# A change to a kernel

A Trainium2 kernel in raw Bass. Each change is traced through the code before it is run; then its result is given, and at the end why.

## The inputs

From the reference program:

~~~python
D_MODEL = 1024
BATCH = 1
SEQ = 256
DEPTH = 2
GRID_W = 64
CTX_LEN = 256
EPS = 1e-6
N_BRANCH = 3
F32 = jnp.float32
CONV_DIM = 512
CONV_WIDTH = 31
GLA_HEADS = 4
GLA_DK = 64
GLA_DV = 128
GLA_RANK = 16
GLA_GATE_NORM = 16.0
GLA_CHUNK = 64
GLA_QK = GLA_HEADS * GLA_DK
GLA_V = GLA_HEADS * GLA_DV
ROPE_BASE = 10000.0
NA_HEADS = 8
NA_HD = 64
NA_DIM = NA_HEADS * NA_HD
NA_KH = 8
NA_KW = 16
NA_QR = 8
NA_QC = 16
PEER_HEADS = 8
PEER_NKEYS = 128
PEER_EXPERTS = PEER_NKEYS * PEER_NKEYS
PEER_TOPK = 16
PEER_DKEY = 256
PEER_CHUNK = 128
IN_SPLITS = (2 * CONV_DIM, GLA_QK, GLA_QK, GLA_V, GLA_V, 2 * GLA_RANK, NA_DIM, NA_DIM, NA_DIM, N_BRANCH * D_MODEL)
IN_DIM = sum(IN_SPLITS)
kernel_name = 'hybrid_conv_gla_natten_peer_dit'
_drawn_inputs = setup_inputs
def setup_inputs(seed: int = 0) -> dict:
    key = jax.random.key(seed)
    ks = iter(jax.random.split(key, 40))
    D = D_MODEL
    L = DEPTH
    def nrm(shape, scale):
        return jax.random.normal(next(ks), shape, jnp.float32) * scale
    return {
        'x': nrm((BATCH, SEQ, D), 1.0),
        'c': nrm((BATCH, D), 1.0),
        'ctx': nrm((BATCH, CTX_LEN, D), 1.0),
        'c_ctx': nrm((D,), 1.0),
        'w_mod': nrm((L, D, 6 * D), 0.5 * D ** -0.5),
        'b_mod': nrm((L, 6 * D), 0.02),
        'norm1_g': 1.0 + nrm((L, D), 0.05),
        'norm2_g': 1.0 + nrm((L, D), 0.05),
        'w_in': nrm((L, D, IN_DIM), D ** -0.5),
        'b_gate': nrm((L, N_BRANCH * D), 0.02),
        'conv_w': nrm((L, CONV_WIDTH, CONV_DIM), CONV_WIDTH ** -0.5),
        'conv_b': nrm((L, CONV_DIM), 0.02),
        'conv_ln_g': 1.0 + nrm((L, CONV_DIM), 0.05),
        'conv_ln_b': nrm((L, CONV_DIM), 0.02),
        'w_conv_o': nrm((L, CONV_DIM, D), CONV_DIM ** -0.5),
        'gla_wa2': nrm((L, 2, GLA_RANK, GLA_QK), GLA_RANK ** -0.5),
        'gla_ba': nrm((L, 2, GLA_QK), 0.1),
        'gla_norm_g': 1.0 + nrm((L, GLA_V), 0.05),
        'w_gla_o': nrm((L, GLA_V, D), GLA_V ** -0.5),
        'na_rpb': nrm((L, NA_HEADS, 2 * NA_KH - 1, 2 * NA_KW - 1), 0.1),
        'w_na_o': nrm((L, NA_DIM, D), NA_DIM ** -0.5),
        'w_out': nrm((L, D, D), D ** -0.5),
        'peer_wq': nrm((L, D, PEER_HEADS * PEER_DKEY), D ** -0.5),
        'peer_keys': nrm((L, PEER_HEADS, 2, PEER_NKEYS, PEER_DKEY // 2), (PEER_DKEY // 2) ** -0.5),
        'peer_u': nrm((L, PEER_EXPERTS, D), D ** -0.5),
        'peer_v': nrm((L, PEER_EXPERTS, D), 1.0),
        'final_g': 1.0 + nrm((D,), 0.05),
    }
def setup_inputs(seed=0):
    import zlib
    import numpy as np
    out = dict(_drawn_inputs(seed))
    spreads = {}
    factors = {'b_gate': 4.209, 'conv_ln_b': 3.514, 'na_rpb': 5.467}
    for name, (base, spread) in spreads.items():
        noise = np.random.default_rng([zlib.crc32(name.encode()), seed]).standard_normal(out[name].shape)
        drawn = base * np.exp(spread * noise) if base else spread * noise
        out[name] = jnp.asarray(drawn.astype(out[name].dtype))
    for name, factor in factors.items():
        out[name] = (out[name] * factor).astype(out[name].dtype)
    return out
~~~

## The kernel

This version passes the check below. Parts that the changes do not touch are left out, as marked.

~~~python
from contextlib import ExitStack
import numpy as np
import concourse.bass as bass
from concourse import mybir
F32 = mybir.dt.float32
F32R = mybir.dt.float32r
U32 = mybir.dt.uint32
ALU = mybir.AluOpType
ACT = mybir.ActivationFunctionType
AX = mybir.AxisListType
P = 128
D = 1024
KC = D // P
S = 256
NT = 2 * S
DEPTH = 2
EPS = 1e-6
GRID_W = 64
CONV, TAPS = 512, 31
HALO = TAPS // 2
CT = CONV // P
GH, GDK, GDV, GR = 4, 64, 128, 16
CH = 64
NCH = NT // CH
GATE_NORM = 16.0
NH, NHD = 8, 64
# ... lines 27 to 29 left out
ET = NKEYS
RING = 8
SPLIT = 3
ONEHOTS = 4
NEG = -3.0e38
PARAMS = {}
# ... lines 36 to 38 left out
    PARAMS[_name] = (_at, _at + _n)
    _at += _n
NPARAM = _at
T_GLU, T_G, T_NQ, T_Q, T_K, T_NK = 0, 8, 12, 16, 18, 20
CHANNEL_TILES = 24
class Count:
    def __init__(self, sem):
        self.sem, self.base, self.made = sem, 0, 0
    def at(self, n):
        return self.base + n
    def link(self, eng, ins):
        ins.then_inc(self.sem, 1)
        self.made += 1
        eng.wait_ge(self.sem, self.base + self.made)
    def close(self):
        self.base, self.made = self.base + self.made, 0
def build_program(nc, A, out, debug=None):
    ctx = ExitStack()
    with ctx:
# ... lines 58 to 62 left out
        def count(name):
            counts.append(Count(sem(name)))
            return counts[-1]
# ... lines 66 to 73 left out
        ring = slab[:, 0:RING * D].rearrange("p (b c) -> p b c", b=RING)
# ... lines 75 to 81 left out
        par = sb("par", [P, DEPTH, NPARAM])
        mods = sb("mods", [P, DEPTH, 48, 2])
        scale1 = sb("scale1", [P, KC, 2])
        cond = sb("cond", [P, KC, 2])
        ident = sb("ident", [P, P])
        ones = sb("ones", [P, P])
        iota = sb("iota", [P, P])
        eps_col = sb("eps_col", [P, 1])
# ... lines 90 to 92 left out
        arena = sb("arena", [P, ET * S])
        def halves_at(name, n, at):
            return nc.alloc_sbuf_tensor_at(name, [P, n, NT], F32R, offset=arena_at + 4 * at)
        psum = ctx.enter_context(nc.psum_tensor("psum", [P, 8, 512], F32))
        def carve(at, n):
            return arena[:, at:at + n]
# ... lines 99 to 101 left out
        conv = carve(16384, 2048).rearrange("p (n t) -> p n t", n=CT)
        o_t = carve(18432, 2048).rearrange("p (n t) -> p n t", n=GH)
        na_t = carve(20480, 2048).rearrange("p (n t) -> p n t", n=4)
        work = 22528
# ... lines 106 to 113 stand in the diff
            return carve(at, n * NT).rearrange("p (n t) -> p n t", n=n)
        f_q, f_k = (tiles(work), tiles(0)), (tiles(work + 1024), tiles(1024))
        f_qe, f_ke = (tiles(work + 2048), tiles(20480)), (tiles(work + 3072), tiles(work + 8640))
# ... lines 117 to 122 left out
        w_a = carve(work + 7744, 256).rearrange("p (k c) -> p k c", k=KC)
        wa2 = carve(work + 8000, 512).rearrange("p (z c) -> p z c", z=2)
        rope = carve(work + 8512, 512).rearrange("p (n t) -> p n t", n=2)
        swap = carve(work + 9024, 128)
        resets = carve(work + 9152, 512)
# ... lines 128 to 141 left out
        mod_row = arena[0:2, work:work + 6 * D]
# ... lines 143 to 157 left out
        hot = carve(17408, 2048).rearrange("p (h k c) -> p h k c", h=PH, k=PK)
# ... lines 159 to 164 stand in the diff
        stage_in = count("stage_input_landed")
        pe_done = count("pe_group_done")
        act_done = count("act_step_done")
        dve_done = count("dve_step_done")
# ... lines 169 to 181 left out
        onehots_made = count("onehots_made")
        columns_made = count("column_onehots_by_act")
        distance_made = count("column_distances_by_act")
# ... lines 185 to 190 stand in the diff
        na_biased = count("na_bias_added")
        na_inverted = count("na_sum_inverted")
        na_exped = count("na_exponentials_made")
# ... lines 194 to 201 left out
        ring_rounds = [0]
        raw_loads = [0] * SPLIT
        def first_blocks(sp, src, after=None):
            for n in range(SPLIT):
                if after is not None:
                    last = max(m for m in range(after) if m % SPLIT == n)
                    sp.wait_ge(lo_made.sem, lo_made.at(last + 1))
                sp.dma_start(raw[n], src[n]).then_inc(raw_landed[n], 16)
        def load_blocks(sp, src, n_blocks):
            def load(n, slot, value):
                sp.wait_ge(lo_made.sem, value)
                sp.dma_start(raw[slot], src[n]).then_inc(raw_landed[slot], 16)
# ... lines 214 to 243 left out
        def col(l, name, i):
            a = PARAMS[name][0] + i
            return par[:, l, a:a + 1]
        def start():
            block = nc.Block()
            with block as block:
                @block.sync
                def _(sp):
                    sp.dma_start(xT[:], A["x"]).then_inc(par_in.sem, 16)
                    sp.dma_start(par[:], A["params"]).then_inc(par_in.sem, 16)
                    sp.dma_start(cond[:], A["cond"]).then_inc(par_in.sem, 16)
                    sp.dma_start(ident[:], A["ident"]).then_inc(par_in.sem, 16)
                    sp.dma_start(iota[:], A["iota"]).then_inc(par_in.sem, 16)
                @block.vector
                def _(dve):
                    nc.vector.memset(ones[:], 1.0)
                    nc.vector.memset(eps_col[:], EPS)
                @block.scalar
# ... lines 262 to 324 stand in the diff
            nt = ns * S
            cols = slice(streams[0] * S, streams[0] * S + nt)
            mod = mods[:, l]
            sh, sc = (0, 8) if which == 0 else (24, 32)
            g0, g1 = PARAMS["norm1" if which == 0 else "norm2"]
            with nc.Block() as block:
                @block.sync
                def _(sp):
                    if next_weights is not None:
                        first_blocks(sp, next_weights)
                @block.scalar
                def _(act):
# ... lines 337 to 339 left out
                    nc.scalar.activation(nrs[:, 0:nt], psum[:, 0, 0:nt], ACT.Sqrt, bias=eps_col[:],
                                         scale=1.0 / D).then_inc(act_done.sem, 1)
# ... lines 342 to 350 left out
                def _(pe):
                    for k in range(KC):
                        pe.wait_ge(act_done.sem, act_done.at(k + 1))
                        mm = nc.tensor.matmul(psum[:, 0, 0:nt], ones[:], nsq[:, k, 0:nt], start=(k == 0), stop=(k == KC - 1))
                    mm.then_inc(pe_done.sem, 1)
                    pe_done.made += 1
                @block.vector
                def _(dve):
# ... lines 359 to 370 left out
                    for k in range(KC):
                        dve.wait_ge(act_done.sem, act_done.at(KC + 1 + (ns + 1) * (k + 1)))
                        nc.vector.tensor_tensor(to_lo[:, k, 0:nt], to[:, k, 0:nt], to_hi[:, k, 0:nt].bitcast(F32),
                                                ALU.subtract).then_inc(dve_done.sem, 1)
                    dve_done.made += KC * ns + KC
            end_stage()
        def projection_and_conv(l, nt):
            ns = nt // S
            n_blocks = 32
            first_conv = 8
# ... lines 381 to 387 stand in the diff
                return n + 1 if n < 8 else 8 + (n >= 11) + (n >= 15) + max(0, n - 15)
            with nc.Block() as block:
# ... lines 390 to 396 stand in the diff
                        pe.wait_ge(lo_made.sem, lo_made.at(n + 1))
                        if 8 <= n < 16:
                            if n == 12:
                                pe.wait_ge(tile_act.sem, tile_act.at(evacuations(11)))
# ... lines 401 to 407 left out
                        else:
                            c = tile_of(n)
                            if c >= SPLIT:
                                back = n - SPLIT if n < 8 or n >= 16 + SPLIT else n - 8 - SPLIT
                                pe.wait_ge(tile_act.sem, tile_act.at(evacuations(back)))
                            width = nt if c < T_K else NT
                            for k in range(KC):
# ... lines 415 to 431 stand in the diff
                        hi(act, n)
                    for n in range(n_blocks):
                        if n < 8 or n >= 16:
                            c = tile_of(n)
                            width = nt if c < T_K else NT
                            act.wait_ge(split_used.sem, split_used.at(n + 1))
                            func = ACT.Sigmoid if 4 <= n < 8 else ACT.Copy
                            scale = NHD ** -0.5 if T_NQ <= c < T_Q else 1.0
                            nc.scalar.activation(proj[:, c, 0:width], psum[:, c % SPLIT, 0:width], func,
                                                 scale=scale).then_inc(tile_act.sem, 1)
                        elif n in (11, 15):
                            act.wait_ge(split_used.sem, split_used.at(n + 1))
                            nc.scalar.copy(v_tok if n == 11 else nv_tok, psum[:, 4:8, :]).then_inc(tile_act.sem, 1)
# ... lines 445 to 461 stand in the diff
                        dve.wait_ge(tile_act.sem, tile_act.at(evacuations(4 + c)))
                        dve.wait_ge(dve_done.sem, dve_done.at(1))
                        nc.vector.tensor_tensor(
                            upad[:, c, 0:ns, HALO:HALO + S], proj[:, T_GLU + c, 0:nt].rearrange("p (s t) -> p s t", s=ns),
                            proj[:, T_GLU + 4 + c, 0:nt].rearrange("p (s t) -> p s t", s=ns), ALU.mult).then_inc(dve_done.sem, 1)
# ... lines 467 to 481 left out
                    for n in range(n_blocks):
# ... lines 483 to 486 left out
                        if n >= first_conv:
                            for _ in range(6 if nt == NT else 10):
                                if taps < TAPS * CT:
                                    tap(taps)
                                    taps += 1
# ... lines 492 to 525 stand in the diff
                                                  start=(k == 0), stop=(k == KC - 1))
                        mm.then_inc(pe_done.sem, 1)
                    for i in range(4):
                        nc.tensor.matmul(psum[:, 6 + i // 2, (i % 2) * S:(i % 2) * S + S], swap, proj[:, T_Q + i, 0:S],
                                         start=True, stop=True).then_inc(pe_done.sem, 1)
                    for z in range(2):
                        pe.wait_ge(act_done.sem, act_done.at(z + 1))
                        for n in range(2):
                            mm = nc.tensor.matmul(psum[:, 2 + 2 * z + n, :], wa2[0:GR, z, n * P:n * P + P], a_t[0:GR, z, :],
# ... lines 535 to 540 stand in the diff
                        act.wait_ge(pe_done.sem, pe_done.at(z + 1))
                        nc.scalar.copy(a_t[0:GR, z, :], psum[0:GR, z, :]).then_inc(act_done.sem, 1)
                    act.wait_ge(pe_done.sem, pe_done.at(8))
# ... lines 544 to 558 stand in the diff
                        dve_done.link(dve, nc.vector.tensor_tensor(tmp, psum[:, 6 + i // 2, (i % 2) * S:(i % 2) * S + S],
# ... lines 560 to 565 stand in the diff
                    dve.wait_ge(act_done.sem, act_done.at(8))
                    dve_done.link(dve, nc.vector.scalar_tensor_tensor(out=decay, in0=decay, scalar=0.0, in1=runsum,
                                                                      op0=ALU.min, op1=ALU.subtract))
                    for i in range(4):
# ... lines 570 to 577 stand in the diff
            w = nt // P
            def chunks(x):
                return x.rearrange("p n (c i) -> p (n c) i", i=CH)
            with nc.Block() as block:
                @block.vector
                def _(dve):
# ... lines 584 to 586 left out
                    for z in range(2):
                        nc.vector.tensor_tensor(chunks(f_q[z]), bc[z], bc[z][:, :, mid[z]:mid[z] + 1].to_broadcast(n),
                                                ALU.subtract).then_inc(gla_dve[z].sem, 1)
                        nc.vector.tensor_tensor(chunks(f_ke[z]), bc[z][:, :, end[z]:end[z] + 1].to_broadcast(n), bc[z],
                                                ALU.subtract).then_inc(gla_dve[z].sem, 1)
                    for z in range(2):
                        dve.wait_ge(gla_act[z].sem, gla_act[z].at(2))
                        nc.vector.tensor_tensor(f_ke[z], f_ke[z], k, ALU.mult).then_inc(gla_dve[z].sem, 1)
                        nc.vector.tensor_tensor(f_k[z], f_k[z], k, ALU.mult).then_inc(gla_dve[z].sem, 1)
                        for j, f in ((3, f_q[z]), (4, f_qe[z])):
                            dve.wait_ge(gla_act[z].sem, gla_act[z].at(j))
# ... lines 598 to 603 stand in the diff
                            nc.vector.tensor_copy(ke_tok[z][:, :, n * P:n * P + P],
                                                  psum[:, 4 * z + 2 + n, :].rearrange("p (t c) -> p t c", t=4)).then_inc(gla_dve[z].sem, 1)
                @block.scalar
                def _(act):
                    s = 1.0 / GATE_NORM
                    for z in range(2):
                        act.wait_ge(gla_dve[z].sem, gla_dve[z].at(2))
                        nc.scalar.activation(f_k[z], f_q[z], ACT.Exp, scale=-s).then_inc(gla_act[z].sem, 1)
                        nc.scalar.activation(f_ke[z], f_ke[z], ACT.Exp, scale=s).then_inc(gla_act[z].sem, 1)
                        act.wait_ge(gla_act[z].sem, gla_act[z].at(1))
# ... lines 614 to 619 stand in the diff
                            nc.scalar.copy(attm[z][:, 0:w, i::2, :], psum[:, 4 * z + i, :].rearrange(
                                "p (t h i) -> p t h i", t=4, h=2)[:, 0:w]).then_inc(gla_act[z].sem, 1)
                @block.gpsimd
                def _(pool):
# ... lines 624 to 630 left out
# ... lines 631 to 637 stand in the diff
                                mm = nc.tensor.transpose(psum[:, 4 * z + 2 + n, tt * P:tt * P + P],
                                                         f_ke[z][:, n, tt * P:tt * P + P], ident[:])
                            mm.then_inc(gla_pe[z].sem, 1)
                        pe.wait_ge(gla_dve[z].sem, gla_dve[z].at(5))
                        for i in range(2):
                            for c in range(nt // CH):
                                for n in range(2):
                                    rows = slice(i * GDK, i * GDK + GDK)
# ... lines 646 to 650 left out
            for z in range(2):
# ... lines 652 to 657 stand in the diff
            shown = [[c < nt // CH for c in o] for o in order]
            before = [[sum(4 + x[j] for j in range(n)) for n in range(NCH + 1)] for x in shown]
            groups = [[sum(1 + x[j] for j in range(n)) for n in range(NCH + 1)] for x in shown]
# ... lines 661 to 666 stand in the diff
                    for n in range(NCH):
                        for z in range(2):
                            c = order[z][n]
                            tt, half = c // 2, slice((c % 2) * CH, (c % 2) * CH + CH)
                            if n >= 2:
                                pe.wait_ge(gla_dve[z].sem, gla_dve[z].at(before[z][n - 1]))
                            for h in range(GH):
                                rows = slice((h % 2) * GDK, (h % 2) * GDK + GDK)
# ... lines 675 to 725 left out
                def _(act):
                    nc.scalar.activation(osq, o, ACT.Square).then_inc(act_done.sem, 1)
                    nc.scalar.activation(g, g, ACT.Silu).then_inc(act_done.sem, 1)
                    act.wait_ge(pe_done.sem, pe_done.at(1))
                    nc.scalar.activation(ors, psum[:, 0:4, 0:nt], ACT.Sqrt, bias=eps_col[:],
                                         scale=1.0 / GDV).then_inc(act_done.sem, 1)
                    act_done.made += 3
                @block.tensor
                def _(pe):
                    pe.wait_ge(act_done.sem, act_done.at(1))
                    for h in range(GH):
                        mm = nc.tensor.matmul(psum[:, h, 0:nt], ones[:], osq[:, h, :], start=True, stop=True)
                    mm.then_inc(pe_done.sem, 1)
                    pe_done.made += 1
                @block.vector
                def _(dve):
                    dve.wait_ge(act_done.sem, act_done.at(3))
                    dve_done.link(dve, nc.vector.reciprocal(ors, ors))
                    dve_done.link(dve, nc.vector.tensor_tensor(ors, ors, g, ALU.mult))
                    for h in range(GH):
                        nc.vector.scalar_tensor_tensor(out=o[:, h, :], in0=o[:, h, :], scalar=col(l, "gla_g", h),
                                                       in1=ors[:, h, :], op0=ALU.mult, op1=ALU.mult).then_inc(dve_done.sem, 1)
                    dve_done.made += GH
# ... lines 749 to 874 left out
                def _(sp):
                    load_blocks(sp, A["w_merge"][l], n_blocks)
                    first_blocks(sp, A["w_out"][l], after=n_blocks)
# ... lines 878 to 949 left out
                def _(sp):
                    load_blocks(sp, A["w_out"][l], KC)
                    first_blocks(sp, A["w_query"][l], after=KC)
# ... lines 953 to 962 left out
                def _(act):
                    hi(act, 0)
                    for k in range(KC):
                        nc.scalar.copy(mg_hi[:, k, 0:nt], merged[:, k, 0:nt]).then_inc(act_done.sem, 1)
                    act_done.made += KC
                    for n in range(1, KC):
                        hi(act, n)
# ... lines 970 to 984 left out
        def top16(dve, rows):
# ... lines 986 to 1001 left out
            dve_done.made += 5 * len(rows)
# ... lines 1003 to 1019 stand in the diff
# ... lines 1020 to 1028 left out
                    for n in range(n_blocks):
# ... lines 1030 to 1034 left out
                        mm.then_inc(split_used.sem, 1)
                        if n == 1:
                            pe.wait_ge(stage_in.sem, stage_in.at(16))
                            scores(0)
# ... lines 1039 to 1046 stand in the diff
                        lo(pool, n)
                @block.scalar
                def _(act):
# ... lines 1050 to 1055 left out
                    for n in range(n_blocks):
                        act.wait_ge(split_used.sem, split_used.at(n + 1))
                        nc.scalar.copy(qry[:, n, :], psum[:, n % 4, 0:S]).then_inc(query_out.sem, 1)
                        if n + SPLIT < n_blocks:
                            hi(act, n + SPLIT)
# ... lines 1061 to 1068 stand in the diff
                @block.vector
                def _(dve):
                    full = [P, PH, PK, PK]
                    for h in range(PH + 1):
                        rows = []
# ... lines 1074 to 1103 left out
                    dve.sem_inc(picks_made.sem, 1)
                    dve.wait_ge(act_done.sem, act_done.at(1))
                    dve_done.link(dve, nc.vector.tensor_reduce(
                        gsum[:, 0, :], picked[:, 2].rearrange("p t (h k) -> p (t h) k", h=PH), AX.X, ALU.add))
                    dve_done.link(dve, nc.vector.reciprocal(gsum[:, 1, :], gsum[:, 0, :]))
# ... lines 1109 to 1118 stand in the diff
            picks_made.made += 1
            end_stream(n_blocks)
            with nc.Block() as block:
                @block.tensor
                def _(pe):
                    for n in range(3):
                        for tt in range(2):
                            mm = nc.tensor.transpose(psum[:, n, tt * P:tt * P + P], picked[:, n, tt, :], ident[:])
                        mm.then_inc(pe_done.sem, 1)
                    pe_done.made += 3
                @block.vector
                def _(dve):
                    for n in range(3):
                        dve.wait_ge(pe_done.sem, pe_done.at(n + 1))
                        nc.vector.tensor_copy(sel_t[:, n, :], psum[:, n, 0:S])
            end_stage()
        def peer_gates(l):
            rounds = S // 4 // ONEHOTS
# ... lines 1137 to 1139 left out
                def _(sp):
                    first_blocks(sp, A["w_expert"][l])
# ... lines 1142 to 1236 left out
                def _(sp):
                    load_blocks(sp, A["w_expert"][l], n_blocks)
# ... lines 1239 to 1257 left out
                    def one(r, b):
                        up(r, b)
                        i = tile_at(r, b)
                        if i is None or i >= 2:
                            down(r, b - 2, first=(i == 2))
# ... lines 1263 to 1327 left out
                def _(act):
                    for k in range(KC):
                        nc.scalar.activation(nsq[:, k, 0:S], xT[:, k, 0:S], ACT.Square).then_inc(act_done.sem, 1)
                    act.wait_ge(pe_done.sem, pe_done.at(1))
                    nc.scalar.activation(nrs[:, 0:S], psum[:, 0, 0:S], ACT.Sqrt, bias=eps_col[:],
                                         scale=1.0 / D).then_inc(act_done.sem, 1)
                    act_done.made += KC + 1
                @block.tensor
                def _(pe):
                    for k in range(KC):
                        pe.wait_ge(act_done.sem, act_done.at(k + 1))
                        mm = nc.tensor.matmul(psum[:, 0, 0:S], ones[:], nsq[:, k, 0:S], start=(k == 0), stop=(k == KC - 1))
                    mm.then_inc(pe_done.sem, 1)
                    pe_done.made += 1
                @block.vector
                def _(dve):
                    dve.wait_ge(act_done.sem, act_done.at(KC + 1))
                    dve_done.link(dve, nc.vector.reciprocal(nrs[:, 0:S], nrs[:, 0:S]))
                    for k in range(KC):
                        nc.vector.scalar_tensor_tensor(out=hT[:, k, 0:S], in0=xT[:, k, 0:S], scalar=par[:, 0, g0 + k:g0 + k + 1],
                                                       in1=nrs[:, 0:S], op0=ALU.mult, op1=ALU.mult).then_inc(dve_done.sem, 1)
                    dve_done.made += KC
                @block.sync
                def _(sp):
                    sp.wait_ge(dve_done.sem, dve_done.at(1 + KC))
                    sp.dma_start(out, hT[:, :, 0:S]).then_inc(out_done.sem, 16)
                    sp.wait_ge(out_done.sem, out_done.at(16))
                    out_done.made += 16
            end_stage()
        def dump(name, ap):
            if debug and name in debug:
                with nc.Block() as block:
                    @block.sync
                    def _(sp):
                        sp.dma_start(debug[name], ap).then_inc(out_done.sem, 16)
                        sp.wait_ge(out_done.sem, out_done.at(16))
# ... lines 1364 to 1370 stand in the diff
            if l == 0:
                dump("h", hT[:])
# ... lines 1373 to 1380 stand in the diff
            if l == 0:
                dump("conv", conv)
# ... lines 1383 to 1420 left out
    at = np.cumsum([0, 1024, 256, 256, 512, 512, 32, 512, 512, 512, 3072]).tolist()
# ... lines 1422 to 1447 left out
    swap = np.zeros((P, P), np.float32)
    swap[np.arange(1, P, 2), np.arange(0, P, 2)] = -1.0
    swap[np.arange(0, P, 2), np.arange(1, P, 2)] = 1.0
# ... lines 1451 to 1462 left out
    A = {n: nc.dram_tensor(f"in_{n}", a.shape, mybir.dt.from_np(a.dtype), kind="ExternalInput").ap() for n, a in arrays.items()}
# ... lines 1464 to 1468 left out
~~~

## The check

Each version is built for the chip and then run in the instruction-level simulator with its race detector on. The run must end, and the outputs must be finite and agree with the reference within bounds. A version can fail by a data race, a semaphore race, a deadlock, NaN or inf, wrong values, a read of memory that it has not written, or a refusal by the build. The simulator fills memory that was never written with NaN and refuses most reads of bytes that still belong to an earlier tile. The race detector takes semaphore waits and drains, with what follows from them, as order. Queue order serves between TensorE's matmuls and transposes, except in the row-tile case below; on another engine it does not order a compute instruction's write after an earlier compute instruction's read, whatever the distance. It also counts as data races, when nothing orders them, two engines on one PSUM bank and 32-partition quadrant, reads included; two matmuls from different row tiles of one tiling mode into one bank and quadrant; and two Pool instructions in which different Q7 cores both read or both write the same 16 partitions, the cores being counted from each operand's start partition. A wait on an engine's compute instruction covers its earlier compute instructions. Most reads of SBUF or PSUM bytes last written under another tensor's name are refused, padding included.

## Change 1, to the kernel above

~~~diff
--- before.py
+++ after.py
@@ -106,8 +106,9 @@
         ph_hi, ph_lo = halves_at("ph_hi", KC, 18432), halves_at("ph_lo", KC, 18432 + 4096)
         work_conv = 26624
         upad = carve(work_conv, CT * 2 * (S + 2 * HALO)).rearrange("p (n s t) -> p n s t", n=CT, s=2)
-        sq = carve(work_conv + 2304, 2048).rearrange("p (n t) -> p n t", n=CT)
-        stat = carve(work_conv + 4352, 1024).rearrange("p (n t) -> p n t", n=2)
+        sq = carve(20480, 2048).rearrange("p (n t) -> p n t", n=CT)
+        MOD_ROWS = 18432
+        stat = carve(19456, 1024).rearrange("p (n t) -> p n t", n=2)
         decay = carve(0, 2048).rearrange("p (n t) -> p n t", n=4)
         runsum = carve(2048, 2048).rearrange("p (n t) -> p n t", n=4)
         def tiles(at, n=2):
@@ -159,6 +160,8 @@
         picked = carve(19456, 768).rearrange("p (n t u) -> p n t u", n=3, t=2)
         gsum = carve(20224, 32).rearrange("p (n u) -> p n u", n=2)
         landed = [sem(f"block_landed_{b}") for b in range(RING)]
+        rows_out = count("mod_rows_copied")
+        columns_in = count("mod_columns_in_psum")
         used = count("mod_block_used")
         split_used = count("split_block_used")
         par_in = count("param_landed")
@@ -185,6 +188,7 @@
         gates_made = count("gates_in_psum")
         gates_out = count("gates_evacuated")
         tile_act = count("tile_evacuated_by_act")
+        norm_pe, norm_act, norm_dve = count("conv_norm_sums"), count("conv_norm_act_step"), count("conv_norm_dve_step")
         gla_dve, gla_act, gla_pe = ([count(f"gla_{what}_{z}") for z in range(2)] for what in ("scaled", "factors", "products"))
         na_scored = count("na_scores_in_psum")
         na_maxed = count("na_maximum_taken")
@@ -262,63 +266,78 @@
                 def _(act):
                     act.wait_ge(par_in.sem, 80)
                     nc.scalar.activation(cond[:], cond[:], ACT.Silu)
-                    act.sem_inc(tile_act.sem, 8)
             par_in.made = 80
-            tile_act.made = 8
             end_stage()
-        def modulation_parts(l, first, last, bank, ring_free=None):
-            before = ring_rounds[0]
-            rounds = last - first
-            def sync(sp):
+        class Modulation:
+            def __init__(self, l, first, last, bank, row_at=work):
+                self.l, self.first, self.rounds, self.bank = l, first, last - first, bank
+                self.rows = arena[0:2, row_at:row_at + self.rounds * D]
+                self.before = ring_rounds[0]
+            def load(self, sp):
                 def load_round(r, fresh):
                     for b in range(RING):
                         if not fresh:
-                            sp.wait_ge(used.sem, (before + r - 1) * RING + b + 1)
-                        sp.dma_start(ring[:, b, :], A["w_mod"][l, (first + r) * RING + b]).then_inc(landed[b], 16)
-                if ring_free:
-                    ring_free(sp)
+                            sp.wait_ge(used.sem, (self.before + r - 1) * RING + b + 1)
+                        sp.dma_start(ring[:, b, :], A["w_mod"][self.l, (self.first + r) * RING + b]).then_inc(landed[b], 16)
                 load_round(0, True)
-                with sp.Fori(1, rounds) as r:
+                with sp.Fori(1, self.rounds) as r:
                     load_round(r, False)
-            def tensor(pe):
-                with pe.Fori(0, rounds) as c:
-                    pe.wait_ge(tile_act.sem, c * 2 + tile_act.at(0))
+            def products(self, pe, a, b):
+                def one(c, fresh):
+                    if not fresh:
+                        pe.wait_ge(rows_out.sem, c * 2 + rows_out.at(0))
                     for k in range(KC):
-                        pe.wait_ge(landed[k], (c + before + 1) * 16)
+                        pe.wait_ge(landed[k], (c + self.before + 1) * 16)
                         for n in range(2):
-                            mm = nc.tensor.matmul(psum[0:2, bank + n, :], cond[:, k, :], ring[:, k, n * 512:n * 512 + 512],
+                            mm = nc.tensor.matmul(psum[0:2, self.bank + n, :], cond[:, k, :], ring[:, k, n * 512:n * 512 + 512],
                                                   start=(k == 0), stop=(k == KC - 1))
                         mm.then_inc(used.sem, 1)
-                pe.wait_ge(tile_act.sem, tile_act.at(2 * rounds))
-                for n in range(8 * rounds):
-                    mm = nc.tensor.transpose(psum[:, bank, 2 * n:2 * n + 2], mod_row[:, n * P:n * P + P], ident[0:2, 0:2])
-                mm.then_inc(pe_done.sem, 1)
-            def scalar(act):
-                with act.Fori(0, rounds) as c:
-                    act.wait_ge(used.sem, c * 8 + used.at(8))
+                one(a, True)
+                if b > a + 1:
+                    with pe.Fori(a + 1, b) as c:
+                        one(c, False)
+            def copy_rows(self, act, a, b):
+                with act.Fori(a, b) as c:
+                    act.wait_ge(used.sem, c * RING + used.at(RING))
                     for n in range(2):
-                        nc.scalar.copy(mod_row[:, bass.ds(c * D + n * 512, 512)], psum[0:2, bank + n, :]).then_inc(tile_act.sem, 1)
-            def vector(dve):
-                dve.wait_ge(pe_done.sem, pe_done.at(1))
-                a = PARAMS["b_mod"][0] + 8 * first
-                m = psum[:, bank, 0:16 * rounds].rearrange("p (n s) -> p n s", s=2)
+                        nc.scalar.copy(self.rows[:, bass.ds(c * D + n * 512, 512)],
+                                       psum[0:2, self.bank + n, :]).then_inc(rows_out.sem, 1)
+            def columns(self, pe, a, b):
+                pe.wait_ge(rows_out.sem, rows_out.at(2 * b))
+                for n in range(8 * a, 8 * b):
+                    mm = nc.tensor.transpose(psum[:, self.bank, 2 * n:2 * n + 2], self.rows[:, n * P:n * P + P], ident[0:2, 0:2])
+                mm.then_inc(columns_in.sem, 1)
+                columns_in.made += 1
+            def add_bias(self, dve, a, b):
+                dve.wait_ge(columns_in.sem, columns_in.at(columns_in.made))
+                lo_, hi_ = 8 * (self.first + a), 8 * (self.first + b)
+                m = psum[:, self.bank, 16 * a:16 * b].rearrange("p (n s) -> p n s", s=2)
+                at = PARAMS["b_mod"][0]
                 for s in range(2):
-                    dve_done.link(dve, nc.vector.tensor_tensor(mods[:, l, 8 * first:8 * last, s], m[:, :, s],
-                                                               par[:, l, a:a + 8 * rounds], ALU.add))
-            def finish():
-                used.made += rounds * RING
-                tile_act.made += 2 * rounds
-                pe_done.made += 1
-                ring_rounds[0] += rounds
-            return sync, tensor, scalar, vector, finish
-        def modulation(l):
-            sync, tensor, scalar, vector, finish = modulation_parts(l, 0, 6, 0)
+                    dve_done.link(dve, nc.vector.tensor_tensor(mods[:, self.l, lo_:hi_, s], m[:, :, s],
+                                                               par[:, self.l, at + lo_:at + hi_], ALU.add))
+            def finish(self):
+                used.made += self.rounds * RING
+                rows_out.made += 2 * self.rounds
+                ring_rounds[0] += self.rounds
+        def modulation(l, first, last):
+            mod = Modulation(l, first, last, 0)
+            n = last - first
             with nc.Block() as block:
-                block.sync(sync)
-                block.tensor(tensor)
-                block.scalar(scalar)
-                block.vector(vector)
-            finish()
+                @block.sync
+                def _(sp):
+                    mod.load(sp)
+                @block.tensor
+                def _(pe):
+                    mod.products(pe, 0, n)
+                    mod.columns(pe, 0, n)
+                @block.scalar
+                def _(act):
+                    mod.copy_rows(act, 0, n)
+                @block.vector
+                def _(dve):
+                    mod.add_bias(dve, 0, n)
+            mod.finish()
             end_stage()
         def adaln(l, which, streams, to, to_hi, to_lo, next_weights):
             ns = len(streams)
@@ -381,7 +400,6 @@
             acc = [conv[:, c, 0:nt].rearrange("p (s t) -> p s t", s=ns) for c in range(CT)]
             w0 = PARAMS["conv_w"][0]
             cw = par[:, l, w0:w0 + TAPS * CT].rearrange("p (w c) -> p w c", c=CT)
-            before_norm = 5 + CT * TAPS
             def tile_of(n):
                 return n if n < 8 else n - 8
             def evacuations(n):
@@ -390,7 +408,10 @@
                 @block.sync
                 def _(sp):
                     load_blocks(sp, A["w_proj"][l], n_blocks)
-                    first_blocks(sp, A["w_merge"][l], after=n_blocks)
+                    for to, src in ((w_a, A["w_a"][l]), (wa2[0:GR], A["wa2"][l]), (rope, A["rope"]), (swap, A["swap"]),
+                                    (resets, A["resets"])):
+                        sp.dma_start(to, src).then_inc(stage_in.sem, 16)
+                    stage_in.made += 80
                 @block.tensor
                 def _(pe):
                     for n in range(n_blocks):
@@ -415,17 +436,6 @@
                                 mm = three(psum[:, c % SPLIT, 0:width], halves(n, k),
                                            (ph_hi[:, k, 0:width], ph_lo[:, k, 0:width]), k == 0, k == KC - 1)
                         mm.then_inc(split_used.sem, 1)
-                    pe.wait_ge(dve_done.sem, dve_done.at(before_norm))
-                    for c in range(CT):
-                        mm = nc.tensor.matmul(psum[:, 3, 0:nt], ones[:], conv[:, c, 0:nt], start=(c == 0), stop=(c == CT - 1))
-                    mm.then_inc(pe_done.sem, 1)
-                    for c in range(CT):
-                        pe.wait_ge(act_done.sem, act_done.at(c + 1))
-                        if c == 0:
-                            pe.wait_ge(tile_act.sem, tile_act.at(evacuations(15)))
-                        mm = nc.tensor.matmul(psum[:, 4, 0:nt], ones[:], sq[:, c, 0:nt], start=(c == 0), stop=(c == CT - 1))
-                    mm.then_inc(pe_done.sem, 1)
-                    pe_done.made += 2
                 @block.scalar
                 def _(act):
                     for n in range(SPLIT):
@@ -445,17 +455,6 @@
                         if n + SPLIT < n_blocks:
                             hi(act, n + SPLIT)
                     tile_act.made += evacuations(n_blocks - 1)
-                    for c in range(CT):
-                        act.wait_ge(dve_done.sem, dve_done.at(before_norm + 1 + c + 1))
-                        nc.scalar.activation(sq[:, c, 0:nt], conv[:, c, 0:nt], ACT.Square).then_inc(act_done.sem, 1)
-                    act.wait_ge(pe_done.sem, pe_done.at(2))
-                    nc.scalar.activation(stat[:, 1, 0:nt], psum[:, 4, 0:nt], ACT.Sqrt, bias=eps_col[:],
-                                         scale=1.0 / CONV).then_inc(act_done.sem, 1)
-                    for c in range(CT):
-                        act.wait_ge(dve_done.sem, dve_done.at(before_norm + 1 + CT + 1 + c + 1))
-                        nc.scalar.activation(conv[:, c, 0:nt], conv[:, c, 0:nt], ACT.Silu,
-                                             bias=col(l, "ln_b", c)).then_inc(act_done.sem, 1)
-                    act_done.made += CT + 1 + CT
                 @block.vector
                 def _(dve):
                     def glu(c):
@@ -492,34 +491,17 @@
                     while taps < TAPS * CT:
                         tap(taps)
                         taps += 1
-                    n = before_norm
-                    dve.wait_ge(pe_done.sem, pe_done.at(1))
-                    nc.vector.tensor_scalar(stat[:, 0, 0:nt], psum[:, 3, 0:nt], 1.0 / CONV, None,
-                                            ALU.mult).then_inc(dve_done.sem, 1)
-                    dve.wait_ge(dve_done.sem, dve_done.at(n + 1))
-                    for c in range(CT):
-                        nc.vector.tensor_tensor(conv[:, c, 0:nt], conv[:, c, 0:nt], stat[:, 0, 0:nt],
-                                                ALU.subtract).then_inc(dve_done.sem, 1)
-                    dve.wait_ge(act_done.sem, act_done.at(CT + 1))
-                    nc.vector.reciprocal(stat[:, 1, 0:nt], stat[:, 1, 0:nt]).then_inc(dve_done.sem, 1)
-                    dve.wait_ge(dve_done.sem, dve_done.at(n + 1 + CT + 1))
-                    for c in range(CT):
-                        nc.vector.scalar_tensor_tensor(
-                            out=conv[:, c, 0:nt], in0=conv[:, c, 0:nt], scalar=col(l, "ln_g", c), in1=stat[:, 1, 0:nt],
-                            op0=ALU.mult, op1=ALU.mult).then_inc(dve_done.sem, 1)
-                    dve_done.made += n + 1 + CT + 1 + CT
+                    dve_done.made += 5 + CT * TAPS
             end_stream(n_blocks)
-        def gla_features(l):
+        def gla_features(l, nt, mod):
             with nc.Block() as block:
-                @block.sync
-                def _(sp):
-                    for to, src in ((w_a, A["w_a"][l]), (wa2[0:GR], A["wa2"][l]), (rope, A["rope"]), (swap, A["swap"]),
-                                    (resets, A["resets"])):
-                        sp.dma_start(to, src).then_inc(stage_in.sem, 16)
-                    stage_in.made += 80
+                if mod:
+                    @block.sync
+                    def _(sp):
+                        mod.load(sp)
                 @block.tensor
                 def _(pe):
-                    pe.wait_ge(stage_in.sem, stage_in.at(80))
+                    pe.wait_ge(stage_in.sem, stage_in.at(0))
                     for z in range(2):
                         for k in range(KC):
                             mm = nc.tensor.matmul(psum[0:GR, z, :], w_a[:, k, z * GR:z * GR + GR], hT[:, k, :],
@@ -535,6 +517,18 @@
                                                   start=True, stop=True)
                         mm.then_inc(pe_done.sem, 1)
                     pe_done.made += 8
+                    for c in range(CT):
+                        mm = nc.tensor.matmul(psum[:, 0, 0:nt], ones[:], conv[:, c, 0:nt], start=(c == 0), stop=(c == CT - 1))
+                    mm.then_inc(norm_pe.sem, 1)
+                    for c in range(CT):
+                        pe.wait_ge(norm_act.sem, norm_act.at(c + 1))
+                        mm = nc.tensor.matmul(psum[:, 1, 0:nt], ones[:], sq[:, c, 0:nt], start=(c == 0), stop=(c == CT - 1))
+                    mm.then_inc(norm_pe.sem, 1)
+                    norm_pe.made += 2
+                    if mod:
+                        pe.wait_ge(dve_done.sem, dve_done.at(12))
+                        mod.products(pe, 0, 1)
+                        mod.columns(pe, 0, 1)
                 @block.scalar
                 def _(act):
                     for z in range(2):
@@ -544,15 +538,28 @@
                     for i in range(4):
                         nc.scalar.activation(decay[:, i, :], psum[:, 2 + i, :], ACT.Identity,
                                              bias=col(l, "ba", i)).then_inc(act_done.sem, 1)
+                    for c in range(CT):
+                        act.wait_ge(norm_dve.sem, norm_dve.at(1 + c + 1))
+                        nc.scalar.activation(sq[:, c, 0:nt], conv[:, c, 0:nt], ACT.Square).then_inc(norm_act.sem, 1)
                     act.wait_ge(dve_done.sem, dve_done.at(12 + 1))
                     nc.scalar.activation(runsum, runsum, ACT.Exp, scale=-1.0).then_inc(act_done.sem, 1)
                     act.wait_ge(act_done.sem, act_done.at(7))
                     nc.scalar.activation(runsum, runsum, ACT.Ln, bias=1.0).then_inc(act_done.sem, 1)
                     act_done.made += 8
+                    act.wait_ge(norm_pe.sem, norm_pe.at(2))
+                    nc.scalar.activation(stat[:, 1, 0:nt], psum[:, 1, 0:nt], ACT.Sqrt, bias=eps_col[:],
+                                         scale=1.0 / CONV).then_inc(norm_act.sem, 1)
+                    if mod:
+                        mod.copy_rows(act, 0, 1)
+                    for c in range(CT):
+                        act.wait_ge(norm_dve.sem, norm_dve.at(1 + CT + 1 + c + 1))
+                        nc.scalar.activation(conv[:, c, 0:nt], conv[:, c, 0:nt], ACT.Silu,
+                                             bias=col(l, "ln_b", c)).then_inc(norm_act.sem, 1)
+                    norm_act.made += CT + 1 + CT
                 @block.vector
                 def _(dve):
                     dve.wait_ge(pe_done.sem, pe_done.at(6))
-                    dve.wait_ge(stage_in.sem, stage_in.at(80))
+                    dve.wait_ge(stage_in.sem, stage_in.at(0))
                     for i in range(4):
                         x = proj[:, T_Q + i, 0:S]
                         tmp = f_q[0][:, 0, 0:S]
@@ -560,6 +567,13 @@
                                                                    rope[:, 1, :], ALU.mult))
                         dve_done.link(dve, nc.vector.tensor_tensor(x, x, rope[:, 0, :], ALU.mult))
                         dve_done.link(dve, nc.vector.tensor_tensor(x, x, tmp, ALU.add))
+                    dve.wait_ge(norm_pe.sem, norm_pe.at(1))
+                    nc.vector.tensor_scalar(stat[:, 0, 0:nt], psum[:, 0, 0:nt], 1.0 / CONV, None,
+                                            ALU.mult).then_inc(norm_dve.sem, 1)
+                    dve.wait_ge(norm_dve.sem, norm_dve.at(1))
+                    for c in range(CT):
+                        nc.vector.tensor_tensor(conv[:, c, 0:nt], conv[:, c, 0:nt], stat[:, 0, 0:nt],
+                                                ALU.subtract).then_inc(norm_dve.sem, 1)
                     dve.wait_ge(act_done.sem, act_done.at(6))
                     dve_done.link(dve, nc.vector.scalar_tensor_tensor(out=runsum, in0=decay, scalar=-1.0, in1=decay,
                                                                       op0=ALU.mult, op1=ALU.max))
@@ -570,8 +584,18 @@
                         step = 1 if i < 2 else -1
                         dve_done.link(dve, nc.vector.tensor_tensor_scan(
                             runsum[:, i, ::step], resets, decay[:, i, ::step], 0.0, ALU.mult, ALU.add))
+                    dve.wait_ge(norm_act.sem, norm_act.at(CT + 1))
+                    nc.vector.reciprocal(stat[:, 1, 0:nt], stat[:, 1, 0:nt]).then_inc(norm_dve.sem, 1)
+                    dve.wait_ge(norm_dve.sem, norm_dve.at(1 + CT + 1))
+                    for c in range(CT):
+                        nc.vector.scalar_tensor_tensor(
+                            out=conv[:, c, 0:nt], in0=conv[:, c, 0:nt], scalar=col(l, "ln_g", c), in1=stat[:, 1, 0:nt],
+                            op0=ALU.mult, op1=ALU.mult).then_inc(norm_dve.sem, 1)
+                    norm_dve.made += 1 + CT + 1 + CT
+                    if mod:
+                        mod.add_bias(dve, 0, 1)
             end_stage()
-        def gla_scaled(l, nt):
+        def gla_scaled(l, nt, mod):
             mid, end = (CH // 2, CH // 2 - 1), (CH - 1, 0)
             b = [runsum[:, 2 * z:2 * z + 2, :] for z in range(2)]
             bc = [x.rearrange("p n (c i) -> p (n c) i", i=CH) for x in b]
@@ -598,6 +622,8 @@
                             nc.vector.scalar_tensor_tensor(out=f[:, :, 0:nt], in0=q, scalar=GDK ** -0.5, in1=f[:, :, 0:nt],
                                                            op0=ALU.mult, op1=ALU.mult).then_inc(gla_dve[z].sem, 1)
                         nc.vector.memset(state[z], 0.0).then_inc(gla_dve[z].sem, 1)
+                    if mod:
+                        mod.add_bias(dve, 1, 2)
                     for z in range(2):
                         for n in range(2):
                             dve.wait_ge(gla_pe[z].sem, gla_pe[z].at(n + 1))
@@ -614,6 +640,8 @@
                         nc.scalar.activation(f_q[z], f_q[z], ACT.Exp, scale=s).then_inc(gla_act[z].sem, 1)
                         nc.scalar.activation(f_qe[z], b[z], ACT.Exp, scale=s).then_inc(gla_act[z].sem, 1)
                         nc.scalar.activation(chunk_decay[z], bc[z][:, :, end[z]], ACT.Exp, scale=s).then_inc(gla_act[z].sem, 1)
+                    if mod:
+                        mod.copy_rows(act, 1, 2)
                     for z in range(2):
                         for i in range(2):
                             act.wait_ge(gla_pe[z].sem, gla_pe[z].at(3 + i))
@@ -631,7 +659,12 @@
                     pool_done.made += 4
                 @block.tensor
                 def _(pe):
+                    if mod:
+                        mod.products(pe, 1, 2)
                     for z in range(2):
+                        if mod and z == 1:
+                            mod.columns(pe, 1, 2)
+                            pe.wait_ge(dve_done.sem, dve_done.at(2))
                         pe.wait_ge(gla_dve[z].sem, gla_dve[z].at(3))
                         for n in range(2):
                             for tt in range(4):
@@ -652,6 +685,8 @@
                 gla_dve[z].made += 9
                 gla_act[z].made += 7
                 gla_pe[z].made += 4
+            if mod:
+                mod.finish()
             end_stage()
         def gla_scan(l, nt):
             order = ([4, 5, 6, 7, 0, 1, 2, 3], [7, 6, 5, 4, 3, 2, 1, 0])
@@ -661,6 +696,7 @@
             with nc.Block() as block:
                 @block.sync
                 def _(sp):
+                    first_blocks(sp, A["w_merge"][l])
                     na_tables(sp, l)
                 @block.tensor
                 def _(pe):
@@ -1003,17 +1039,16 @@
             dve.wait_ge(dve_done.sem, dve_done.at(dve_done.made))
         def peer_choice(l, modulate=None):
             n_blocks = 2 * PH
-            def queries_done(sp):
-                sp.wait_ge(split_used.sem, split_used.at(n_blocks))
-            beside = modulation_parts(*modulate, 6, queries_done) if modulate else None
+            mod = Modulation(*modulate, 6) if modulate else None
             with nc.Block() as block:
                 @block.sync
                 def _(sp):
                     sp.dma_start(keys, A["keys"][l]).then_inc(stage_in.sem, 16)
                     stage_in.made += 16
                     load_blocks(sp, A["w_query"][l], n_blocks)
-                    if beside:
-                        beside[0](sp)
+                    if mod:
+                        sp.wait_ge(split_used.sem, split_used.at(n_blocks))
+                        mod.load(sp)
                 @block.tensor
                 def _(pe):
                     def scores(h):
@@ -1039,8 +1074,9 @@
                         if n % 2 == 0 and n > 2:
                             scores(n // 2 - 1)
                     scores(PH - 1)
-                    if beside:
-                        beside[1](pe)
+                    if mod:
+                        mod.products(pe, 0, mod.rounds)
+                        mod.columns(pe, 0, mod.rounds)
                 @block.gpsimd
                 def _(pool):
                     for n in range(n_blocks):
@@ -1061,8 +1097,8 @@
                         if n == 1 or (n % 2 == 0 and n > 2):
                             copy_scores(n // 2 - 1 if n > 2 else 0)
                     copy_scores(PH - 1)
-                    if beside:
-                        beside[2](act)
+                    if mod:
+                        mod.copy_rows(act, 0, mod.rounds)
                     act.wait_ge(picks_made.sem, picks_made.at(1))
                     g = picked[:, 2]
                     act_done.link(act, nc.scalar.activation(g, g, ACT.Exp))
@@ -1109,10 +1145,10 @@
                     g = picked[:, 2].rearrange("p t (h k) -> p (t h) k", h=PH)
                     dve_done.link(dve, nc.vector.tensor_tensor(
                         g, g, gsum[:, 1, :].unsqueeze(2).to_broadcast([P, 2 * PH, PK]), ALU.mult))
-                    if beside:
-                        beside[3](dve)
-            if beside:
-                beside[4]()
+                    if mod:
+                        mod.add_bias(dve, 0, mod.rounds)
+            if mod:
+                mod.finish()
             query_out.made += n_blocks
             score_made.made += PH
             score_out.made += PH
@@ -1364,7 +1400,8 @@
                         out_done.made += 16
                 end_stage()
         start()
-        modulation(0)
+        modulation(0, 0, 2)
+        modulation(0, 4, 6)
         for l in range(DEPTH):
             nt = NT if l == 0 else S
             adaln(l, 0, (0, 1), hT, ph_hi, ph_lo, A["w_proj"][l])
@@ -1373,8 +1410,9 @@
             projection_and_conv(l, nt)
             if l == 0:
                 dump("proj", proj)
-            gla_features(l)
-            gla_scaled(l, nt)
+            mod = Modulation(0, 2, 4, 6, MOD_ROWS) if l == 0 else None
+            gla_features(l, nt, mod)
+            gla_scaled(l, nt, mod)
             gla_scan(l, nt)
             gla_output(l, nt)
             neighbourhood(l, nt)
~~~

### Trace

1. The diff, in its order.
   - `sq` moves to words 20480..22528 and `stat` to 19456..20480; `MOD_ROWS` = 18432.
   - New counts: `rows_out`, `columns_in`, `norm_pe/act/dve`. The 8 initial increments of `tile_act` go.
   - `modulation_parts` becomes class `Modulation` with `load`, `products`, `copy_rows`, `columns`, `add_bias`, `finish`, so that one modulation can span stages.
   - Projection loses the w_merge prefetch and the layer norm, and gains five DMAs on `stage_in`.
   - `gla_features` gains the norm (banks 0, 1) and round 0 of the modulation (banks 6, 7); `gla_scaled` gains round 1.
   - `gla_scan` issues the w_merge prefetch; `peer_choice` uses the class; layer 0 starts with parts 0-1 and 4-5.

2. Space. `ph_hi` covers 18432..22528, and `sq`/`stat` lie inside it. Is a half read while they are written? The norm now runs in `gla_features`, after `end_stream`, and the printed features matmuls read `hT`, not the halves. `sq` and `stat` are written through `arena` (Square, `tensor_scalar`, Sqrt) before they are read, so the name rule holds. The mod rows take 2*1024 words: row 0 at 18432..19456, row 1 at 19456..20480, which is `stat`. `copy_rows(act, 0, 1)` in features writes row 0 only; row 1 comes in the next stage, after the last `stat` read. `o_t` has the same words and the printed features and scaled lines do not touch it. `f_qe[1]` at 20480 follows `sq` by a stage. This closes on the printed lines; a few carves are left out.

3. The five setup DMAs. `w_a` at 30272 up to the end of `resets` at 32192 lies beyond `upad` (26624..28912) and `ph_lo` (ending at 26624). `stage_in.made += 80` in projection, and features waits `stage_in.at(0)`. With the counts closed at stage end, the base holds the 80, so PE and DVE both wait for all the data. The body of `end_stage` is left out, but `Count.close` does exactly this arithmetic.

4. Ring counts. `modulation(0,0,2)` has before = 0; `(0,4,6)` has 2; `Modulation(0,2,4)` has 4. In features round 0, PE waits `landed[k]` >= (0+4+1)*16 = 80. SP reloads slot b after `used` >= 4*8+b+1 = 33+b, which the round 0 matmul on that slot supplies. Round 1 waits 96. `used` and `rows_out` are advanced only in `finish`, after `gla_scaled`, so their bases stay put across the features stage: row copies wait `used.at(8)`, then 8 more. `columns` waits `rows_out.at(2)`, then at(4). These agree.

5. The features norm. Bank 0 and 1 first hold the `a_t` products; PE has waited `act_done.at(z + 1)` for both copies before it writes the norm sums there. Banks 6 and 7 hold the swap products; `pe.wait_ge(dve_done.sem, dve_done.at(12))` covers the DVE reads before `products` writes them. Can the chain lock? DVE rope needs `pe_done` 6; `stat` 0 needs `norm_pe` 1; the squares need `norm_dve` 2..5; DVE's wait for `act_done` 6 is met before the squares; ACT's Exp needs `dve_done` 13, which follows. Sqrt needs `norm_pe` 2, the reciprocal needs `norm_act` 5, and Silu needs `norm_dve` 7..10. `copy_rows` sits before Silu and needs only PE products, behind `dve_done` 12. No cycle.

6. `add_bias` in features. It waits `columns_in.at(columns_in.made)`, where `made` is a Python value at the time the line is traced. In features the functions stand as sync, tensor, scalar, vector; `columns` has run `columns_in.made += 1` before `add_bias` is traced, so the target is base+1. The same order holds in `modulation` and in `peer_choice` (tensor, then vector). Closed there.

7. `add_bias` in `gla_scaled`. Here the printed order is `@block.vector` first, then scalar, gpsimd, and `@block.tensor` last. Is `made` already 1 when `mod.add_bias(dve, 1, 2)` is traced? Features' increment was closed into the base at `end_stage`, so `made` = 0. `mod.columns(pe, 1, 2)` with its increment comes later in the text. Traced in written order, the wait becomes `columns_in.at(0)`, a value already reached in features. If instead the count had not been closed, `made` would be 1 from features and the wait would again name the earlier transpose group. Either way the second group of transposes is not waited for.

8. What this wait was to order. PE in `gla_scaled` starts with `mod.products(pe, 1, 2)`, writing partitions 0-1 of banks 6 and 7 as soon as `landed` reaches 96; ACT copies those banks; before z = 1 PE transposes into `psum[:, 6, 16:32]`. `add_bias` reads `psum[:, 6, 16:32]` on DVE. Does another DVE wait supply the order? Before it DVE waits `gla_act[z].at(2)`, at(3), at(4). ACT issues those exponentials before `copy_rows(act, 1, 2)`, and they depend on `gla_dve` only, so they imply nothing about the products, the row copies or the columns. The `gla_pe` waits stand after `add_bias`. So nothing orders the DVE read with the PE writes of bank 6, quadrant 0, or with ACT's read of it. The Trainium skill's PSUM page says that two engines on one bank and quadrant at once raise a collision, reads included, and that the hardware does not arbitrate.

9. Could PE's `pe.wait_ge(dve_done.sem, dve_done.at(2))` help? It stands after `columns`, and orders only the later z = 1 transposes after the adds. The adds can finish early, and the transposes of step 8 remain unordered with them. The values would also be wrong, since columns 16..31 hold leftovers or partial products, but the race is there on any schedule for the detector. Had the wait been right, the order would run: z = 0 work needs `gla_dve[0]` at 3 and 5, made before `add_bias`; no deadlock.

10. The remaining places. `products(pe, 1, 2)` skips the `rows_out` wait for c = 1, and the features stage end covers the first copy. `gla_scan` prefetches w_merge after the ring's readers are done. The bias slices are `8*(2+a)` in both `mods` and `par`, consistent. Operands are legal: DVE takes one PSUM input.

11. Ranking. One fault stands: the `gla_scaled` bias add waits on a target computed before its producer is counted, leaving a DVE read of bank 6 beside PE writes and an ACT read. It occurs in layer 0, before any output. The rest closes. The doubt is only whether functions are traced in written order. The forecast is a data race on a PSUM bank.

Verdict before the run: it fails with a data race (chance of passing: 8 in 100).

### Result

The version failed with a data race.

~~~text
PsumBankConflict: PSUM bank conflict (core 0): DVE READ(psum) and the earlier PE WRITE(psum) both use PSUM bank 6, partitions 0-31, and nothing orders them: the earlier instruction is PE instruction #941 and engine DVE is only synchronized with PE instructions through #928.
Prior Instruction I-2248 :  PE Matmult wait:S[block_landed_6]>=96 out=[dt.float32@psum_set+3072:[[4096, 2], [1, 512]]] in=[dt.float32@slab_set+6144:[[9216, 128], [1, 512]], dt.float32@cond_set+12:[[16, 128], [1, 2]]] start_tensor_calc=False stop_tensor_calc=False tile_size=(128, 32) tile_position=(0, 0) 
Current Instruction I-2173 : DVE TensorTensor wait:S[mod_columns_in_psum]>=3 out=[dt.float32@mods_set+48:[[192, 128], [2, 8]]] in=[dt.float32@psum_set+3088:[[4096, 128], [2, 8]], dt.float32@par_set+24:[[480, 128], [1, 8]]] op=AluOpType.add  update:S[dve_step_done]++1
~~~

## Trying a fix

Step 7 found it. The message's `mod_columns_in_psum` >= 3 is the features transpose group's total; `gla_scaled` needs 4. Its DVE add reads bank 6 beside the round 1 products (`block_landed_6` >= 96). Counting inside `add_bias` makes the target independent of textual order at every call.

~~~diff
--- before.py
+++ after.py
@@ -308,6 +308,6 @@
                     mm = nc.tensor.transpose(psum[:, self.bank, 2 * n:2 * n + 2], self.rows[:, n * P:n * P + P], ident[0:2, 0:2])
                 mm.then_inc(columns_in.sem, 1)
+            def add_bias(self, dve, a, b):
                 columns_in.made += 1
-            def add_bias(self, dve, a, b):
                 dve.wait_ge(columns_in.sem, columns_in.at(columns_in.made))
                 lo_, hi_ = 8 * (self.first + a), 8 * (self.first + b)
~~~

Each `columns` call has one `add_bias`, so the waits become 1, 2, 3 and 4 up to `gla_scaled`. The fourth follows `rows_out` and the transposes, which orders DVE after the PE writes and the ACT reads of bank 6. The new risk is a deadlock, but PE's z = 0 waits on `gla_dve` 3 and 5 are met before `add_bias`. Left-out lines may still hide a second fault. Chance of passing: 84 in 100.

The patched version passed the check.

The pass confirms that the wait now reaches the fourth transpose group, and that the hidden second fault which the forecast feared does not show in the check; a chip run was not made. The patch cures the fault: it only moves the Python increment ahead of the wait that needs it. It takes back no part of the change, and the check passes with the other printed waits as they were.

## Why change 1 failed

The rule comes from the code: a wait target read from a Python counter is fixed when its line is traced, so a helper that reads a counter advanced in another engine's function gets the right target only where that function has been traced first, as in `gla_features`.

Before the change the bias add waited the fixed `pe_done.at(1)`, which adds 1 to `base` and does not read `made`, so the order of the functions could not alter the target.

A chip is exposed too, if the two accesses overlap in time: the Trainium skill's PSUM page says that TensorE and VectorE on one bank and quadrant at once raise `PSUM_COLLISION` and corrupt reads. The add can also take old columns (not run).

The trace in hindsight. Step 7 decided it, and step 8 named the bank that the message prints.

One step is false, in its wording. Step 8 says the exponentials "depend on `gla_dve` only"; ACT also waits `gla_act[z].at(1)`, its own count. This adds no order with the products, so the conclusion stands.

Step 8 also closed "nothing orders" although the first lines of the DVE function are left out; the message confirms it for the PE write, and says nothing of ACT's read. Steps 2, 3 and 10 rested on left-out lines for `end_stage`, some carves and the readers of the ring; the patched version's pass settles those for the checker.

The result settles the doubt about tracing order: the printed wait is 3, not 4. Step 9's "The values would also be wrong" is not run.

To carry over. When a helper's wait target is read from a Python counter that another engine's helper advances, check in each block which engine function is traced first. Compare the resulting number with the increments already made in earlier stages.
